# A change to a kernel

A Trainium2 kernel in raw Bass. Each change is traced through the code before it is run; then its result is given, and at the end why.

## The inputs

From the reference program:

~~~python
D_MODEL = 2048
BATCH = 1
SEQ = 256
DEPTH = 2
HEAD_DIM = 128
N_HEADS_A = D_MODEL // HEAD_DIM
N_KV_A = 4
ROT_DIM = HEAD_DIM // 4
IDX_HEADS = 16
IDX_DIM = 64
IDX_ROT = IDX_DIM // 4
TOPK_MAX = 256
N_HEADS_B = D_MODEL // HEAD_DIM
N_KV_B = 4
BLOCK_Q = 128
PLE_DIM = 256
ROPE_THETA = 500000.0
LN_EPS = 1e-5
N_A_LAYERS = DEPTH // 2
N_B_LAYERS = DEPTH - N_A_LAYERS
ALPHA = (2.0 * DEPTH) ** 0.25
BETA = (8.0 * DEPTH) ** -0.25
WIDTH_A = N_HEADS_A * HEAD_DIM
KVW_A = N_KV_A * HEAD_DIM
SPLITS_A = tuple(int(c) for c in np.cumsum([WIDTH_A, KVW_A, KVW_A, WIDTH_A, IDX_HEADS * IDX_DIM, IDX_DIM]))
COLS_A = WIDTH_A + 2 * KVW_A + WIDTH_A + IDX_HEADS * IDX_DIM + IDX_DIM + IDX_HEADS
WIDTH_B = N_HEADS_B * HEAD_DIM
KVW_B = N_KV_B * HEAD_DIM
DEPTH_2 = 1
MIX_WIDTH = D_MODEL
MLA_WIDTH = D_MODEL // 2
HGRN_WIDTH = MIX_WIDTH - MLA_WIDTH
MLA_HEADS = 8
MLA_V_DIM = MLA_WIDTH // MLA_HEADS
MLA_NOPE_DIM = 128
MLA_ROPE_DIM = 64
MLA_Q_RANK = D_MODEL // 4
N_MOD = 6
def setup_inputs(seed=0):
    out = dict(first_inputs(seed))
    for name, value in second_inputs(seed + 1).items():
        if name != "x":
            out[name + "_2"] = value
    return out
def setup_inputs(seed=0):
    import zlib
    import numpy as np
    out = dict(_drawn_inputs(seed))
    spreads = {}
    factors = {'b_mod_2': 3.718,
     'post_mix_g_2': 4.153,
     'pre_mlp_g_2': 4.052,
     'post_mlp_g_2': 4.531,
     'q_norm_g_2': 8.0,
     'kv_norm_g_2': 8.0,
     'hgrn_norm_g_2': 18.612,
     'hgrn_lb_logits_fwd_2': 4.75,
     'hgrn_lb_logits_bwd_2': 4.359}
    for name, (base, spread) in spreads.items():
        noise = np.random.default_rng([zlib.crc32(name.encode()), seed]).standard_normal(out[name].shape)
        drawn = base * np.exp(spread * noise) if base else spread * noise
        out[name] = __import__('jax').numpy.asarray(drawn.astype(out[name].dtype))
    for name, factor in factors.items():
        out[name] = (out[name] * factor).astype(out[name].dtype)
    return out
~~~

## The kernel

This version passes the check below. Parts that the changes do not touch are left out, as marked.

~~~python
from collections import defaultdict, namedtuple
from contextlib import ExitStack
import concourse.bass as bass
from concourse import mybir
F32 = mybir.dt.float32
F32R = mybir.dt.float32r
I32 = mybir.dt.int32
U8 = mybir.dt.uint8
ACT = mybir.ActivationFunctionType
ALU = mybir.AluOpType
AXX = mybir.AxisListType.X
P = 128
RB = 2
# ... lines 14 to 83 left out
    at, slots, counts, before = 0, [], [], []
# ... lines 85 to 95 left out
    return slots, counts, before, sorted((last[k], k) for k in range(4))
# ... lines 97 to 106 left out
class Lane:
# ... lines 108 to 110 left out
    def at(self, key="step"):
        return self.base.get(key, 0) + self.n[key]
# ... lines 113 to 120 left out
    def loop(self, count, per, body, first=0):
        if count == 1:
            body(first)
            return
        if count <= 0:
            return
        start = {k: self.at(k) for k in set(per) | set(self.n)}
        with self.eng.Fori(0, count) as i:
            self.base = {k: start[k] + i * per[k] if per.get(k) else start[k] for k in start}
            self.n = defaultdict(int)
            body(i + first if first else i)
            got = {k: n for k, n in self.n.items() if n}
            assert got == {k: n for k, n in per.items() if n}, f"a turn counts {got}"
        self.base = {}
        self.n = defaultdict(int, {k: start[k] + count * per.get(k, 0) for k in start})
def heads_three_deep(lane, per, turn, count, unroll):
# ... lines 137 to 146 left out
    lane.loop(turns, per, body)
# ... lines 148 to 152 left out
def crossed(x, half, flip=False):
# ... lines 154 to 156 left out
    return bass.AP(tensor=x.tensor, offset=x.offset + d, ap=[x.ap[0], [2 * half, x.ap[2][1] // (2 * half)], [plane + half, 2], [1, half]])
# ... lines 158 to 177 left out
def memory(nc, ctx, d, out):
# ... lines 179 to 183 left out
    def sem(name):
        return ctx.enter_context(nc.semaphore(name))
    arena = nc.alloc_sbuf_tensor("arena", [P, WORDS], F32)
    base = nc.lookup_mloc(arena).addr
    def at(name, word, shape, dt=F32):
        n = 1
        for x in shape[1:]:
            n *= x
        assert word + (n // 4 if dt == U8 else n) <= WORDS, (name, word + n)
        return nc.alloc_sbuf_tensor_at(name, shape, dt, offset=base + 4 * word)
    raw_words = 4 * 4 * 512
    raw_arena = nc.alloc_sbuf_tensor("raw", [P, 4, 2048], F32)
    raw_base = nc.lookup_mloc(raw_arena).addr
    m.raw = raw_arena
    def at_raw(name, word, shape, dt=F32):
        n = 1
        for x in shape[1:]:
            n *= x
        assert word + n <= raw_words, (name, word + n)
        return nc.alloc_sbuf_tensor_at(name, shape, dt, offset=raw_base + 4 * word)
    m.hi, m.lo = sb("w_high", [P, RING, 2048], F32R), sb("w_low", [P, RING, 2048], F32R)
    m.xh, m.xl = sb("x_high", [P, KT, T], F32R), sb("x_low", [P, KT, T], F32R)
    m.const = sb("const", [P, NCONST])
    m.ident, m.ones = m.const[:, C_IDENT:C_IDENT + P], m.const[:, C_ONES:C_ONES + P]
    m.tri, m.late, m.ge = (m.const[:, c:c + P] for c in (C_TRI, C_LATE, C_GE))
    m.cond = sb("cond_row", [P, D])
    m.modc = sb("mod_columns", [P, MOD_TILES])
    m.modr = sb("mod_rows", [64, P])
    m.brow = sb("mod_bias_rows", [64, P])
    m.m_krd = sb("m_k_rope_rows", [P, RB, P])
    m.cs = sb("cos_sin", [P, 2, RB, NROT])
    m.st = sb("stats", [P, RB, 4, 6])
    m.mv = sb("mean_var", [P, 2 * RB, 2])
    m.rstd = sb("rstd", [P, 2 * RB])
    m.msq = sb("mean_square", [P, 2 * RB])
    m.x_sq = sb("x_square_sums", [P, RB, 4])
    m.dummy = sb("credit_word", [P, 1])
    m.res = at("residual", 0, [P, RB, D])
    m.posi = at("positions_i", 4096, [P, 2 * RB], I32)
    m.posf = at("positions_f", 4104, [P, 2 * RB])
    m.ang = at("angles", 4112, [P, RB, NROT])
    m.turns = at("angle_turns", 4112 + 2 * NROT, [P, RB, NROT])
    m.rot = at("rotary_rates", 4112 + 4 * NROT, [P, NROT])
    m.x0t = at("x_t", 0, [P, KT, T])
    m.pa = at("proj_a", 4096, [P, RB, 6224])
    m.a_ikt = at("a_index_keys_t", 0, [P, T])
    m.a_ikd = at("a_index_keys_twice", 256, [P, RB, 2, IDX_D])
    m.a_bias = at("a_bias", 1024, [P, 384])
    m.a_bias0 = at("a_causal_bias", 1408, [P, 384])
# ... lines 233 to 241 stand in the diff
    m.a_qt = at("a_q_t", 16544, [P, 2, 2 * T])
    m.a_nm = at("a_neg_max", 3840, [P, NKV, RB, GROUP])
    m.a_sum = at("a_sum", 3872, [P, NKV, RB, GROUP])
    m.a_rs = at("a_inverse_sum", 3904, [P, NKV, RB, GROUP])
    m.row_g = at("row_g", 4096, [P, D])
    m.row_b = at("row_b", 6144, [P, D])
    m.ple_w = at("ple_w", 8192, [P, 2, D])
    m.ple_pt = at("ple_p_t", 12800, [P, 2, T])
    m.ple_s = at("ple_gate", 13312, [P, 2, RB, 512])
    m.pb = at("proj_b", 4096, [P, RB, 5120])
    m.b_kt = at("b_keys_t", 14336, [P, NKV, T])
    m.b_z11 = at("b_scores_11", 15360, [P, NH * HD])
    m.b_qt = at("b_q_t", 17408, [P, 2, 2 * T])
    m.c_g1 = at("c_row_gain", 4096, [P, D])
    m.c_sc = at("c_row_scale", 6144, [P, D])
    m.c_sh = at("c_row_shift", 15360, [P, D])
    m.c_h = at("c_normed", 10240, [P, RB, D])
    m.pf = at("proj_f", 0, [P, RB, 2048])
    m.pq = at("proj_hq", 4096, [P, RB, 1024])
    m.pg = at("proj_hg", 6144, [P, RB, 1024])
    m.pv = at("proj_hi", 8192, [P, RB, 1024])
    m.h_lf = at("h_log_f", 10240, [P, RB, 2048])
    m.h_l0 = at("h_bound_logits", 14336, [P, 2, 2, 1024])
    m.h_e = at("h_decay", 14336, [P, 2, 2, 4, T])
    m.h_t = at("h_one_minus", 20736, [P, RB, 512])
    m.h_at = at("h_weights_t", 20736, [P, 2, 4, P])
    m.h_lfh = at("h_log_f_high", 21760, [P, 2, RB, P], F32R)
    m.h_lfl = at("h_log_f_low", 22272, [P, 2, RB, P], F32R)
    m.m_rg = at("m_norm_rows", 23136, [P, QRANK + KVRANK])
    m.h_kt = at("h_k_t", 23904, [P, 2, T])
    m.h_qt = at("h_q_t", 24416, [P, T])
    m.h_ms = at("h_mean_sq", 24672, [P, RB, HH])
    m.h_r = at("h_rstd", 24688, [P, RB, HH])
    m.pm = at_raw("proj_mla", 3 * 2048, [P, RB, 832])
    m.h_ks = at_raw("h_k_sum", 3 * 2048 + 1664, [P, T])
    m.m_rope = at_raw("m_rope", 3 * 2048 + 1920, [P, 2, ROPE])
    m.h_kd = nc.alloc_sbuf_tensor_at("h_keys", [P, 2, 4, T], F32, offset=nc.lookup_mloc(m.cond).addr)
    m.mq = at("mla_q", 0, [P, RB, MH, 256])
    m.mkv = at("mla_kv", 10240, [P, RB, 2048])
# ... lines 281 to 316 left out
    m.res_d = nc.dram_tensor("residual_kept", (T, D), F32).ap()
    m.s_landed = [sem(f"quarter_landed_{j}") for j in range(4)]
    m.s_raw_used = sem("raw_used")
    m.s_w_high = sem("w_high")
    m.s_w_used = sem("w_used")
    m.s_x_high_ready = sem("x_high_ready")
    m.s_x_low_ready = sem("x_low_ready")
    m.s_y_ready = sem("y_ready")
    m.s_const_landed = sem("const_landed")
    m.s_cond_landed = sem("cond_landed")
    m.s_xt_landed = [sem(f"x_t_landed_{c}") for c in range(4)]
    m.s_x_landed = sem("x_landed")
    m.s_pos_landed = sem("pos_landed")
    m.s_rows_landed = sem("rows_landed")
    m.s_rows2_landed = sem("rows2_landed")
    m.s_gain_rows_landed = sem("gain_rows_landed")
    m.s_x_scale = sem("x_scale")
    m.s_x_gains = sem("x_gains")
    m.s_ple_landed = sem("ple_landed")
    m.s_res_stored = sem("res_stored")
    m.s_out_stored = sem("out_stored")
    m.s_cond_ready = sem("cond_ready")
    m.s_mod_turned = sem("mod_turned")
    m.s_mod_row = sem("mod_row")
    m.s_brow_landed = sem("brow_landed")
    m.s_mod_stored = sem("mod_stored")
    m.s_pool_step = sem("pool_step")
    m.s_act_step = sem("act_step")
    m.s_dve_step = sem("dve_step")
    m.s_pe_step = sem("pe_step")
    m.s_angles_ready = sem("angles_ready")
    m.s_sin_ready = sem("sin_ready")
    m.s_var_ready = sem("var_ready")
    m.s_std_ready = sem("std_ready")
    m.s_ple_full = sem("ple_full")
    m.s_ple_free = sem("ple_free")
    m.s_x4_ready = sem("x4_ready")
    m.s_mlp_done = sem("mlp_done")
    m.s_res2_landed = sem("res2_landed")
    m.s_a_ready = sem("a_ready")
# ... lines 357 to 363 stand in the diff
    m.s_a_relu = sem("a_relu")
    m.s_a_idx_done = sem("a_idx_done")
    m.s_a_roped = sem("a_roped")
    m.s_a_qtp = sem("a_qtp")
    m.s_a_qtc = sem("a_qtc")
    m.s_a_z = sem("a_z")
    m.s_a_zc = sem("a_z_copied")
    m.s_a_nmax = sem("a_nmax")
    m.s_a_p = sem("a_p")
    m.s_a_ptp = sem("a_ptp")
    m.s_a_ptc = sem("a_ptc")
    m.s_a_o = sem("a_o")
    m.s_a_ogr = sem("a_ogr")
    m.s_a_ogt = sem("a_ogt")
    m.s_a_xh = sem("a_xh")
    m.s_a_done = sem("a_done")
    m.s_b_k_t = sem("b_k_t")
    m.s_b_k_copied = sem("b_k_copied")
    m.s_b_qtp = sem("b_qtp")
    m.s_b_qtc = sem("b_qtc")
    m.s_b_z = sem("b_z")
    m.s_b_zc = sem("b_z_copied")
    m.s_b_abs = sem("b_abs")
    m.s_b_l = sem("b_l")
    m.s_b_spr = sem("b_softplus_ready")
    m.s_b_sfx = sem("b_sfx")
    m.s_b_a1 = sem("b_a1")
    m.s_b_ex = sem("b_ex")
    m.s_b_o = sem("b_o")
    m.s_b_ogr = sem("b_ogr")
    m.s_b_ogt = sem("b_ogt")
    m.s_b_xh = sem("b_xh")
    m.s_b_done = sem("b_done")
    m.s_m_ready = sem("m_ready")
    m.s_m_krt_t = sem("m_krt_t")
    m.s_m_krt_c = sem("m_krt_c")
    m.s_m_qtp = sem("m_qtp")
    m.s_m_qtc = sem("m_qtc")
    m.s_m_s = sem("m_s")
    m.s_m_nmax = sem("m_nmax")
# ... lines 404 to 410 left out
    m.s_m_done = sem("m_done")
# ... lines 412 to 465 left out
def logits(m, c):
    w = GROUP * HD
    return m.pa[:, 0, w * c:w * c + w].rearrange("p (h t) -> p h t", h=GROUP), m.a_l1[:, GROUP * c:GROUP * c + GROUP, :]
def sync_program(nc, sp, m, d, out):
    lane = Lane(sp, m.s_pe_step)
    def load_quarter(st, u, j, src):
        at = quarter_at(st, u, j)
# ... lines 473 to 480 left out
    def load_unit(name, u, after=()):
# ... lines 482 to 549 left out
    def unit_by_unit(name):
        for u in range(1 if name == "c_f" else 0, PLAN[name].units):
            load_unit(name, u)
            if (name, u) == ("c_f", 1):
                sp.wait_ge(m.s_w_used, 4 * PLAN["c_f"].g0 + 8)
                for dr in range(2):
                    bring(m.h_md_in[dr][:], d.spans[:, 9 * P * dr:9 * P * (dr + 1)].rearrange("p (b c) -> p b c", b=9), m.s_h_md_landed)
                for dr, lb in enumerate((d.lb_f, d.lb_b)):
                    for slot in range(2):
                        bring(m.h_l0[:, dr, slot, :], rows(lb[slot], 1024), m.s_h_rows)
    for name in ("c_f", "c_hq", "c_hi", "c_mla", "c_hg", "uq", "ukv"):
        unit_by_unit(name)
    sp.wait_ge(m.s_m_pmt, 3)
    unit_by_unit("c_oh")
    sp.wait_ge(m.s_h_am, 2 * HH)
    bring(m.cond[:], rows(d.c, D), m.s_cond_landed)
    unit_by_unit("c_om")
    def x_rows():
        sp.wait_ge(m.s_m_done, MH + 2)
        sp.wait_ge(m.s_mod_stored, 48)
        bring(m.x_ga[:], rows(m.mod_d[2 * D:3 * D], D), m.s_gain_rows_landed)
        bring(m.x_pg[:], rows(d.post_mix_g, D), m.s_gain_rows_landed)
        bring(m.x_g1[:], rows(d.pre_mlp_g, D), m.s_gain_rows_landed)
        bring(m.x_sc[:], rows(m.mod_d[4 * D:5 * D], D), m.s_gain_rows_landed)
        sp.wait_ge(m.s_res_stored, 16)
        bring(m.res[:], m.res_d.rearrange(tokens, p=P), m.s_res2_landed)
        bring(m.x_sh[:], rows(m.mod_d[3 * D:4 * D], D), m.s_rows2_landed)
    x_rows()
    mlp = PLAN["mlp"]
    for u in range(mlp.units):
        load_unit("mlp", u)
    sp.wait_ge(m.s_raw_used, RAW_LAST[0][0] + 5)
    sp.wait_ge(m.s_mod_stored, 64)
    bring(m.z_gm[:], rows(m.mod_d[5 * D:6 * D], D), m.s_rows2_landed)
    sp.wait_ge(m.s_raw_used, RAW_LAST[1][0] + 5)
    bring(m.z_pg[:], rows(d.post_mlp_g, D), m.s_rows2_landed)
    for c in range(4):
        sp.wait_ge(m.s_mlp_done, RB * c + RB)
        bring(out.rearrange(tokens, p=P)[:, :, 512 * c:512 * c + 512], m.res[:, :, 512 * c:512 * c + 512], m.s_out_stored)
    sp.wait_ge(m.s_out_stored, 64)
# ... lines 590 to 596 stand in the diff
            pool.wait_ge(credits[n - 1][0], 1)
        nc.gpsimd.memset(m.dummy[:], 0.0).then_inc(s, k)
# ... lines 599 to 611 stand in the diff
    pool.wait_ge(m.s_h_consts, 64)
    for rb in range(RB):
        pool.wait_ge(m.s_r_free[rb], 6)
        gate = m.pg[:, rb, :].rearrange("p (h e) -> p h e", h=HH)
        nc.gpsimd.tensor_tensor(gate, gate, m.h_ng[:].unsqueeze(1).broadcast_to((P, HH, HD)), ALU.mult).then_inc(m.s_h_gain, 1)
    pool.wait_ge(m.s_h_tr, HH)
    nc.gpsimd.memset(m.mq[:].rearrange("p r h e -> p (r h) e")[:, :, NOPE + ROPE:], 0.0).then_inc(m.s_m_pad, 1)
    pool.wait_ge(m.s_gain_rows_landed, 64)
    nc.gpsimd.tensor_tensor(m.x_pg[:], m.x_pg[:], m.x_ga[:], ALU.mult).then_inc(m.s_x_gains, 1)
    pool.wait_ge(m.s_x_scale, 1)
    nc.gpsimd.tensor_tensor(m.x_g1[:], m.x_g1[:], m.x_sc[:], ALU.mult).then_inc(m.s_x_gains, 1)
def scalar_program(nc, act, m, d):
    lane = Lane(act, m.s_act_step)
    def high(st, u, js=range(4), aside=None):
        n = st.kq * st.width
        for j in js:
            at = quarter_at(st, u, j)
            act.wait_ge(m.s_landed[RAW_SLOT[at]], 16 * RAW_COUNT[at])
            act.wait_ge(m.s_w_used, 4 * (st.g0 + u) + j + 5 - RING)
            act.activation(m.hi[:, slot(st, u, j), 0:n], m.raw[:, RAW_SLOT[at], 0:n], ACT.Copy).then_inc(m.s_w_high, 1)
            if aside:
                aside(j)
    def high_unit(name, u, js=range(4), aside=None):
        high(PLAN[name], u, js, aside)
    def product(st, i, k):
        act.wait_ge(m.s_w_used, 4 * (st.g0 + 2 * i + k) + 8)
        return m.g[:, 2 * k:2 * k + 2, 0:st.width]
    def mod_store(part, first, last):
        act.wait_ge(m.s_mod_row, part)
        act.dma_start(m.mod_d[P * first:P * last].rearrange("(c p) -> c p", p=P), m.modr[0:last - first, :]).then_inc(m.s_mod_stored, 16)
    def mod_bias(first, last):
        act.dma_start(m.brow[0:last - first, :], d.b_mod.rearrange("(c p) -> c p", p=P)[first:last, :]).then_inc(m.s_brow_landed, 16)
    def gemm(name, take, next_too=True, late=0, aside=None):
        st = PLAN[name]
        def by(u):
            return aside and (lambda j: aside(4 * u + j + 4 - RING))
        def turn(i):
            high_unit(name, 2 * i + 1, aside=by(2 * i))
            take(st, i, 0)
            high_unit(name, 2 * i + 2, aside=by(2 * i + 1))
# ... lines 652 to 657 left out
            if aside and late:
                for j in range(min(3, 4 - late), RING):
                    by(2 * i + 1)(j)
            take(st, i, 1)
            if next_too and not late:
                high_unit(st.next, 0, [3])
        gemm_turns(st, turn, tail)
    def keep(tile, col, func=ACT.Copy):
        def take(st, i, k):
            src = product(st, i, k)
            act.activation(tile[:, :, bass.ds(col + st.width * (2 * i + k), st.width)], src, func).then_inc(m.s_g_free[k], 1)
        return take
    def nothing(st, i, k):
        pass
    def high_columns(k0, uses):
        for q in range(uses):
            n = lane.n["T"]
            act.wait_ge(m.s_t_full[n % 2], n // 2 + 1)
            act.activation(m.xh[:, k0 + 2 * q:k0 + 2 * q + 2, :], m.t[:, n % 2, :].rearrange("p (k t) -> p k t", k=2), ACT.Copy)\
               .then_inc(m.s_x_high_ready, 1)
            lane.n["T"] += 1
    def std(n, columns=RB):
        act.wait_ge(m.s_var_ready, n)
        act.activation(m.rstd[:, 0:columns], m.msq[:, 0:columns], ACT.Sqrt).then_inc(m.s_std_ready, 1)
    for c in range(4):
        act.wait_ge(m.s_xt_landed[c], 16)
        act.activation(m.xh[:, 4 * c:4 * c + 4, :], m.x0t[:, 4 * c:4 * c + 4, :], ACT.Copy).then_inc(m.s_x_high_ready, 1)
        high_unit("a_idx", 0, [c])
    mod_bias(0, MODS_FIRST)
    act.wait_ge(m.s_cond_landed, 16)
    act.activation(m.cond[:], m.cond[:], ACT.Silu).then_inc(m.s_cond_ready, 1)
    act.wait_ge(m.s_angles_ready, 1)
    act.activation(m.cs[:, 0], m.turns[:], ACT.Sin).then_inc(m.s_sin_ready, 1)
    act.activation(m.cs[:, 1], m.ang[:], ACT.Sin).then_inc(m.s_sin_ready, 1)
    act.wait_ge(m.s_sin_ready, 2)
    gemm("a_idx", keep(m.pa, 5120))
    def index_aside(b):
        if b == KEYS_AT:
            act.wait_ge(m.s_a_ktp, 1)
            act.activation(m.a_ikt[:], m.u[:, 1, 0:T], ACT.Copy).then_inc(m.s_a_k_copied, 1)
        t = b - DOTS_AT
        if 0 <= t < IDX_PAIRS:
            for hh, bank in enumerate((m.t[:, 1, 0:384], m.u[:, 1, 0:384])):
                act.wait_ge(m.s_a_dots, t + 1)
                act.activation(m.a_rl[:, t % 2, hh], bank, ACT.Relu, scale=IDX_D ** -0.5 * IDX_H ** -0.5).then_inc(m.s_a_relu, 1)
        t = b - DOTS_AT + 1
        if 0 <= t < IDX_PAIRS:
            act.wait_ge(m.s_a_iqt, t + 1)
            act.activation(m.a_iqt[:, t % 2], m.t[:, 0, 0:T], ACT.Copy).then_inc(m.s_a_iqc, 1)
    gemm("a_qkv", keep(m.pa, 0), aside=index_aside)
    def exps(c):
        act.wait_ge(m.s_a_nmax, c + 1)
        lg0, lg1 = logits(m, c)
        for hh in range(GROUP):
            for rb, x in enumerate((lg0[:, hh], lg1[:, hh])):
                act.activation(x, x, ACT.Exp, bias=m.a_nm[:, c, rb, hh:hh + 1], accum_out=m.a_sum[:, c, rb, hh:hh + 1]).then_inc(m.s_a_p, 1)
    def a_scores_aside(b):
        if b == A_KEYS_AT:
            act.wait_ge(m.s_a_ktp, 2)
            act.activation(m.a_kt[:].rearrange("p (a k) t -> p a (k t)", a=2), m.t[:], ACT.Copy).then_inc(m.s_a_k_copied, 1)
        t = b - A_DOTS_AT
        if 0 <= t < PAIRS:
            act.wait_ge(m.s_a_z, t + 1)
            for hh, bank in enumerate((m.t[:, 1], m.u[:, 1])):
                h = HD * (2 * t + hh)
                act.activation(m.pa[:, 0, h:h + HD], bank[:, 0:HD], ACT.Copy, scale=HD ** -0.5).then_inc(m.s_a_zc, 1)
                act.activation(m.a_l1[:, 2 * t + hh], bank[:, HD:3 * HD], ACT.Copy, scale=HD ** -0.5).then_inc(m.s_a_zc, 1)
        t = b - A_DOTS_AT + 1
        if 0 <= t < PAIRS:
            act.wait_ge(m.s_a_qtp, t + 1)
            act.activation(m.a_qt[:, t % 2], m.t[:, 0, :], ACT.Copy).then_inc(m.s_a_qtc, 1)
        if b >= A_DOTS_AT + 4 and (b - A_DOTS_AT) % 2 == 0:
            exps((b - A_DOTS_AT) // 2 - 2)
    gemm("a_gate", keep(m.pa, 3072, ACT.Silu), late=2, aside=a_scores_aside)
    high_unit("a_out", 0, [2])
    def head_high(bank, h):
        return act.activation(m.xh[:, bass.ds(h, 1), :].rearrange("p k t -> p (k t)"), m.t[:, bank, T:2 * T], ACT.Copy)
    def group_high(c, transposed, done):
        act.wait_ge(transposed, c + 1)
        act.activation(m.xh[:, GROUP * c:GROUP * c + GROUP, :].rearrange("p (a k) t -> p a (k t)", a=2), m.pairs[c % 2][:], ACT.Copy).then_inc(done, 1)
    def probs_copied(c):
        for n in range(3):
            i = 3 * c + n
            act.wait_ge(m.s_a_ptp, i + 1)
# ... lines 742 to 774 left out
    def scores_aside(b):
# ... lines 776 to 779 left out
        if 0 <= t < PAIRS:
            act.wait_ge(m.s_b_z, t + 1)
            for hh, bank in enumerate((m.t[:, 1], m.u[:, 1])):
                h = HD * (2 * t + hh)
# ... lines 784 to 977 left out
        for rb in range(RB):
# ... lines 979 to 1001 left out
        for rb in range(RB):
# ... lines 1003 to 1040 left out
def vector_program(nc, dve, m, d):
    lane = Lane(dve, m.s_dve_step)
    stt = dve.scalar_tensor_tensor
# ... lines 1044 to 1057 left out
    def mod_tile(tile, at):
        dve.wait_ge(m.s_landed[RAW_SLOT[at]], 16 * RAW_COUNT[at])
        w = m.raw[:, RAW_SLOT[at], :]
        stt(w, w, 1.0, m.cond[:], ALU.mult, ALU.mult, accum_out=m.modc[:, tile:tile + 1]).then_inc(m.s_raw_used, 1)
    def mod_rows(part, first, last):
# ... lines 1063 to 1066 left out
        dve.tensor_tensor(m.modr[0:n, :], m.u[0:n, 0, 0:P], m.brow[0:n, :], ALU.add).then_inc(m.s_mod_row, 1)
# ... lines 1068 to 1104 left out
    def rope(x, heads, half, rates, rb, tmp, out=None):
# ... lines 1106 to 1109 left out
        for c in range(2):
            lane.did(dve.tensor_tensor(by[c], halves, view[c], ALU.mult))
        lane.sync()
        lane.did(dve.tensor_tensor(out[:, :, 0:half], by[0][:, :, 0, :], by[1][:, :, 1, :], ALU.subtract))
        lane.link(dve.tensor_tensor(out[:, :, half:2 * half], by[1][:, :, 0, :], by[0][:, :, 1, :], ALU.add))
# ... lines 1115 to 1118 left out
        for rb in range(RB):
            lane.did(dve.bn_aggr(m.mv[:, rb, :], m.st[:, rb, 0:n_chunks, :]))
        lane.sync()
    def mean_square():
        mean, var = m.mv[:, 0:RB, 0], m.mv[:, 0:RB, 1]
        lane.link(dve.tensor_tensor(m.msq[:, 0:RB], mean, mean, ALU.mult))
        stt(m.msq[:, 0:RB], m.msq[:, 0:RB], RMS_EPS, var, ALU.add, ALU.add).then_inc(m.s_var_ready, 1)
# ... lines 1126 to 1131 left out
                low_unit(following, 0, [3 if c else 2])
            low_columns(4 * c, 2)
    for c in range(4):
        k = slice(4 * c, 4 * c + 4)
        dve.wait_ge(m.s_x_high_ready, c + 1)
        dve.tensor_tensor(m.xl[:, k, :], m.x0t[:, k, :], m.xh[:, k, :].bitcast(F32), ALU.subtract).then_inc(m.s_x_low_ready, 1)
        lane.n["xh"] += 1
        low_unit("a_idx", 0, [c])
    dve.wait_ge(m.s_pos_landed, 48)
    lane.link(dve.tensor_copy(m.posf[:], m.posi[:]))
    na = ROT_A + ROT_I
    for rb in range(RB):
        lane.did(dve.tensor_scalar(m.ang[:, rb, 0:na], m.rot[:, 0:na], m.posf[:, rb:rb + 1], None, ALU.mult))
        lane.did(dve.tensor_scalar(m.ang[:, rb, na:], m.rot[:, na:], m.posf[:, RB + rb:RB + rb + 1], None, ALU.mult))
    lane.sync()
    lane.link(dve.tensor_scalar(m.turns[:], m.ang[:], 0.15915494309189535, ROUND, ALU.mult, ALU.add))
    lane.link(dve.tensor_scalar(m.turns[:], m.turns[:], ROUND, None, ALU.subtract))
    for part in (TWO_PI_HI, TWO_PI_MID, TWO_PI_LO):
        lane.link(stt(m.ang[:], m.turns[:], -part, m.ang[:], ALU.mult, ALU.add))
    lane.link(dve.tensor_scalar(m.ang[:], m.ang[:], -3.1415925, 3.1415925, ALU.max, ALU.min))
    lane.link(stt(m.turns[:], m.ang[:], -1.0, m.ang[:], ALU.mult, ALU.max))
    dve.tensor_scalar(m.turns[:], m.turns[:], -1.0, 1.5707963267948966, ALU.mult, ALU.add).then_inc(m.s_angles_ready, 1)
    dve.wait_ge(m.s_cond_ready, 1)
    gemm("a_idx")
    products_kept("a_idx")
    dve.wait_ge(m.s_sin_ready, 2)
    for rb in range(RB):
        rope(m.pa[:, rb, 5120:5120 + (IDX_H + 1) * IDX_D].rearrange("p (h e) -> p h e", e=IDX_D)[:, :, 0:2 * ROT_I], IDX_H + 1, ROT_I, ROT_A, rb, m.a_rope)
    dve.wait_ge(m.s_const_landed, 16)
    dve.memset(m.a_bias0[:, P:T], 0.0)
    dve.tensor_copy(m.a_bias0[:, 0:P], m.tri)
    lane.link(dve.tensor_copy(m.a_bias0[:, T:384], m.tri))
    dve.tensor_copy(m.a_score[:], m.a_bias0[:]).then_inc(m.s_a_ready, 1)
    dve.wait_ge(m.s_a_ready, 1)
    blocks = (slice(0, P), slice(P, 384))
    def index_aside(b):
        t, k = b - DOTS_AT, (b - DOTS_AT) % 2
        if 0 <= t < IDX_PAIRS:
            dve.wait_ge(m.s_a_relu, 2 * t + 2)
# ... lines 1171 to 1183 stand in the diff
            lane.sync()
            for rb in range(RB):
                lane.did(dve.match_replace(m.a_score[:, blocks[rb]], m.a_top[:, rb, :], m.a_score[:, blocks[rb]], TAKEN))
            lane.sync()
        if b == BEST_AT + ROUNDS:
            lane.link(dve.tensor_scalar(m.a_bias[:], m.a_score[:], -2e38, NEG, ALU.is_gt, ALU.mult))
            lane.link(dve.tensor_tensor(m.a_bias[:], m.a_bias[:], m.a_bias0[:], ALU.add))
    gemm("a_qkv", aside=index_aside)
    products_kept("a_qkv")
    for rb in range(RB):
        rope(m.pa[:, rb, 0:(NH + NKV) * HD].rearrange("p (h e) -> p h e", e=HD)[:, :, 0:2 * ROT_A], NH + NKV, ROT_A, 0, rb, m.a_rope)
    dve.memset(m.a_nm[:], 0.0).then_inc(m.s_a_roped, 1)
    dve.wait_ge(m.s_a_roped, 1)
    def biased(c):
        dve.wait_ge(m.s_a_zc, 4 * (2 * c + 2))
        lg0, lg1 = logits(m, c)
        for lg, first, last in ((lg0, 0, P), (lg1, P, 384)):
            lane.did(dve.tensor_tensor(lg, lg, m.a_bias[:, first:last].unsqueeze(1).broadcast_to((P, GROUP, last - first)), ALU.add))
        lane.sync()
        lane.did(dve.tensor_reduce(m.a_nm[:, c, 0], lg0, AXX, ALU.max, negate=True))
        dve.tensor_reduce(m.a_nm[:, c, 1], lg1, AXX, ALU.max, negate=True).then_inc(m.s_a_nmax, 1)
    def a_scores_aside(b):
        if 2 <= b - A_DOTS_AT <= 2 * NKV and (b - A_DOTS_AT) % 2 == 0:
            biased((b - A_DOTS_AT) // 2 - 1)
    gemm("a_gate", late=2, aside=a_scores_aside)
    low_unit("a_out", 0, [2])
    def head_low(bank, h):
        xl, xh = (x[:, bass.ds(h, 1), :].rearrange("p k t -> p (k t)") for x in (m.xl, m.xh))
        return dve.tensor_tensor(xl, m.t[:, bank, T:2 * T], xh.bitcast(F32), ALU.subtract)
    def group_low(c, high_ready, done):
        dve.wait_ge(high_ready, c + 1)
        xl, xh = (x[:, GROUP * c:GROUP * c + GROUP, :].rearrange("p (a k) t -> p a (k t)", a=2) for x in (m.xl, m.xh))
        dve.tensor_tensor(xl, m.pairs[c % 2][:], xh.bitcast(F32), ALU.subtract).then_inc(done, 1)
    def a_gated(c):
        dve.wait_ge(m.s_a_p, 2 * GROUP * (c + 1))
        lane.link(dve.reciprocal(m.a_rs[:, c], m.a_sum[:, c]))
        dve.wait_ge(m.s_a_o, c + 1)
        for hh in range(GROUP):
            h, g = slice(HD * hh, HD * hh + HD), 3072 + HD * (GROUP * c + hh)
            for rb in range(RB):
                ins = stt(m.a_og[:, c % 2, rb, h], m.pairs[c % 2][:, rb, h], m.a_rs[:, c, rb, hh:hh + 1], m.pa[:, rb, g:g + HD], ALU.mult, ALU.mult)
                if (hh, rb) != (GROUP - 1, RB - 1):
# ... lines 1226 to 1237 left out
    def norm_and_embed(name_out, name_ple, layer):
        def add(st, i, k):
# ... lines 1240 to 1243 left out
            stt(m.res[:, :, chunk(u)], m.res[:, :, chunk(u)], ALPHA, m.g[:, 2 * k:2 * k + 2, :], ALU.mult, ALU.add).then_inc(m.s_g_free[k], 1)
# ... lines 1245 to 1247 left out
        gemm(name_out, add, late=2)
        lane.sync()
        spread(4)
        dve.tensor_scalar(m.msq[:, 0:RB], m.mv[:, 0:RB, 1], LN_EPS, None, ALU.add).then_inc(m.s_var_ready, 1)
        dve.wait_ge(m.s_rows_landed, 32 * (layer + 1))
        inverse_std(layer + 1)
        def layer_normed(c):
            x = [m.res[:, rb, chunk(c)] for rb in range(RB)]
            for rb in range(RB):
                lane.did(stt(x[rb], x[rb], m.mv[:, rb, 0:1], m.row_g[:, chunk(c)], ALU.subtract, ALU.mult))
            lane.sync()
            for rb in range(RB):
                stt(x[rb], x[rb], m.rstd[:, rb:rb + 1], m.row_b[:, chunk(c)], ALU.mult, ALU.add).then_inc(m.s_y_ready, 1)
# ... lines 1261 to 1263 left out
        def embed(st, i, k):
# ... lines 1265 to 1269 left out
            if (layer, u) == (1, 2):
                dve.wait_ge(m.s_rows2_landed, 48)
                lane.did(stt(m.c_g1[:], m.c_sc[:], 1.0, m.c_g1[:], ALU.add, ALU.mult))
            dve.wait_ge(m.s_g_free[k], s + 2)
            dve.wait_ge(m.s_ple_full, 4 * layer + u + 1)
            dve.tensor_tensor(m.ple_s[:, k], m.ple_s[:, k], m.u[:], ALU.mult).then_inc(m.s_ple_free, 1)
            dve.wait_ge(m.s_ple_free, 4 * layer + u + 2)
            ins = dve.tensor_tensor(x, x, m.ple_s[:, k], ALU.add)
# ... lines 1278 to 1293 left out
    def masked(c):
        dve.wait_ge(m.s_b_zc, 4 * (2 * c + 2))
        z01, z2 = scores(m, c)
        for z in (z01[:, 0], z2):
            z = z.rearrange("p (h t) -> p h t", h=GROUP)
            lane.did(dve.tensor_tensor(z, z, m.late.unsqueeze(1).broadcast_to((P, GROUP, P)), ALU.add))
        lane.sync()
    def magnitudes(c):
        for out, z in zip((m.b_sp[c], m.b_sp2[c]), scores(m, c)):
            stt(out[:], z, -1.0, z, ALU.mult, ALU.min).then_inc(m.s_b_abs, 1)
    def softplus(c):
        dve.wait_ge(m.s_b_l, 2 * c + 2)
        for out, z in zip((m.b_sp[c], m.b_sp2[c]), scores(m, c)):
            stt(out[:], z, 0.0, out[:], ALU.max, ALU.add).then_inc(m.s_b_spr, 1)
# ... lines 1308 to 1312 left out
    def gate_group(c):
        dve.wait_ge(m.s_b_o, c + 1)
        g = 3072 + GROUP * HD * c
        dve.tensor_tensor(m.b_og[:, c % 2], m.pairs[c % 2][:], m.pb[:, :, g:g + GROUP * HD], ALU.mult).then_inc(m.s_b_ogr, 1)
# ... lines 1317 to 1349 left out
    def normed(x, gain, shift, out, following):
        def scaled(c):
            for rb in range(RB):
                lane.did(stt(out[:, rb, chunk(c)], x[:, rb, chunk(c)], m.rstd[:, rb:rb + 1], gain[:, chunk(c)], ALU.mult, ALU.mult))
            lane.sync()
            o = out[:, :, chunk(c)]
            dve.tensor_tensor(o, o, shift[:, chunk(c)].unsqueeze(1).broadcast_to((P, RB, 512)), ALU.add).then_inc(m.s_y_ready, 1)
# ... lines 1357 to 1363 left out
    def forget_gates(u):
# ... lines 1365 to 1368 left out
        lane.link(dve.tensor_scalar(m.h_t[:], f, -1.0, 1.0, ALU.mult, ALU.add))
        lane.link(dve.tensor_tensor(m.h_t[:], m.h_t[:], bound, ALU.mult))
        dve.tensor_tensor(f, f, m.h_t[:], ALU.add).then_inc(m.s_h_fr, 1)
# ... lines 1372 to 1400 left out
    def decayed(h, group):
        dve.wait_ge(m.s_h_ex, 4 * h + 2 * group + 2)
        for l in range(4):
# ... lines 1404 to 1406 left out
            lane.did(dve.tensor_tensor(keys, crossed(m.h_kt[:], half), crossed(e, half), ALU.mult))
            ins = dve.tensor_tensor(crossed(e, half, True), queries, crossed(e, half, True), ALU.mult)
# ... lines 1409 to 1415 left out
    def heads_slot(n):
# ... lines 1417 to 1425 left out
        if h < HH and s == 0:
            dve.wait_ge(m.s_h_k1, h + 1)
            dve.tensor_tensor(m.h_ks[:], m.h_kt[:, 0], m.h_kt[:, 1], ALU.add).then_inc(m.s_h_kc, 1)
# ... lines 1429 to 1444 left out
    def mla_norm(n):
        if n == MLA_STD_SLOT - 1:
# ... lines 1447 to 1456 left out
            lane.link(dve.tensor_tensor(m.msq[:], m.mv[:, :, 0], m.mv[:, :, 0], ALU.mult))
            stt(m.msq[:], m.msq[:], RMS_EPS, m.mv[:, :, 1], ALU.add, ALU.add).then_inc(m.s_var_ready, 1)
        if n == MLA_STD_SLOT + 1:
            inverse_std(4, 2 * RB)
            for s, n0 in parts:
                for rb in range(RB):
                    ins = stt(m.pm[:, rb, s], m.pm[:, rb, s], m.rstd[:, n0 + rb:n0 + rb + 1], m.m_rg[:, s], ALU.mult, ALU.mult)
# ... lines 1464 to 1489 left out
    def h_mean_squares(heads, n):
        dve.wait_ge(m.s_h_sq, RB * n)
        dve.tensor_scalar(m.h_ms[:, :, heads], m.h_ms[:, :, heads], 1.0 / HD, RMS_EPS, ALU.mult, ALU.add).then_inc(m.s_h_ms1, 1)
# ... lines 1493 to 1495 left out
    def h_normed(first, last):
        for h in range(first, last):
            e = slice(HD * h, HD * h + HD)
            for rb in range(RB):
                ins = stt(m.pq[:, rb, e], m.pq[:, rb, e], m.h_r[:, rb, h:h + 1], m.pg[:, rb, e], ALU.mult, ALU.mult)
# ... lines 1501 to 1525 left out
    for rb in range(RB):
# ... lines 1527 to 1533 left out
    def mla_slot(n):
        h, odd = divmod(n - MLA_FIRST_SLOT, 2)
        if 0 <= h < MH and odd:
            dve.wait_ge(m.s_m_s, h + 1)
            lane.link(dve.tensor_reduce(m.m_nm[:, h % 2], m.t[:, 1, :].rearrange("p (r s) -> p r s", r=RB), AXX, ALU.max, negate=True))
            dve.tensor_scalar(m.m_nm[:, h % 2], m.m_nm[:, h % 2], mscale, None, ALU.mult).then_inc(m.s_m_nmax, 1)
        if 0 <= h - 1 < MH and odd:
# ... lines 1541 to 1544 left out
            for rb in range(RB):
                ins = dve.tensor_scalar(m.m_og[:, rb], m.u[:, 1, P * rb:P * rb + P], m.m_rs[:, c % 2, rb:rb + 1], None, ALU.mult)
# ... lines 1547 to 1549 left out
        if 0 <= h - 2 < MH and not odd:
            c = h - 2
            dve.wait_ge(m.s_m_xh, c + 1)
            dve.tensor_tensor(m.xl[:, c, :], m.u[:, 1, T:2 * T], m.xh[:, c, :].bitcast(F32), ALU.subtract).then_inc(m.s_m_done, 1)
# ... lines 1554 to 1561 left out
    def add_mix(b):
# ... lines 1563 to 1565 left out
        dve.tensor_tensor(x, x, m.g[:, 2 * k:2 * k + 2, :], ALU.add).then_inc(m.s_g_free[k], 1)
# ... lines 1567 to 1589 left out
    def mix_gain(c):
        x = m.mix[:, :, chunk(c)]
        lane.did(dve.tensor_tensor(x, x, m.x_pg[:, chunk(c)].unsqueeze(1).broadcast_to((P, RB, 512)), ALU.mult))
# ... lines 1593 to 1608 left out
    for c in range(4):
        for rb in range(RB):
            x = m.res[:, rb, chunk(c)]
            stt(x, m.mix[:, rb, chunk(c)], m.rstd[:, rb:rb + 1], x, ALU.mult, ALU.add).then_inc(m.s_x_added, 1)
    low_unit("mlp", 0, [1])
    dve.wait_ge(m.s_x_sq, 2 * 4)
    lane.link(dve.tensor_reduce(m.msq[:, 0:RB], m.x_sq[:], AXX, ALU.add))
    dve.tensor_scalar(m.msq[:, 0:RB], m.msq[:, 0:RB], 1.0 / D, RMS_EPS, ALU.mult, ALU.add).then_inc(m.s_var_ready, 1)
# ... lines 1617 to 1630 left out
    def hidden_quarter(q, last):
        for k in range(8):
# ... lines 1633 to 1644 left out
            if k >= 4:
                if last and k == 7:
                    dve.wait_ge(m.s_rows2_landed, 96)
                    lane.link(dve.tensor_tensor(m.z_pg[:], m.z_pg[:], m.z_gm[:], ALU.mult))
# ... lines 1649 to 1653 left out
                ins = dve.tensor_tensor(y, y, products, ALU.add) if q else dve.tensor_copy(y, products)
# ... lines 1655 to 1659 left out
    def gain_chunk(c):
        y = m.y[:, :, chunk(c)]
        lane.did(dve.tensor_tensor(y, y, m.z_pg[:, chunk(c)].unsqueeze(1).broadcast_to((P, RB, 512)), ALU.mult))
# ... lines 1663 to 1669 left out
    for c in range(4):
        for rb in range(RB):
            x = m.res[:, rb, chunk(c)]
            stt(x, m.y[:, rb, chunk(c)], m.rstd[:, rb:rb + 1], x, ALU.mult, ALU.add).then_inc(m.s_mlp_done, 1)
def tensor_program(nc, pe, m, d):
    lane = Lane(pe, m.s_pe_step)
# ... lines 1676 to 1694 left out
    def gemm(name, after=None, first=None, aside=None):
# ... lines 1696 to 1714 left out
    def blocks(b, src):
# ... lines 1716 to 1719 left out
    def columns(x, uses, y_total=0, per_chunk=0):
        base = lane.n["y"]
        for q in range(uses):
# ... lines 1723 to 1725 left out
            blocks(b, lambda kt, rb: x[:, rb, T * q + P * kt:T * q + P * kt + P])
        lane.n["y"] += y_total
    def arriving(x, y_total, per_chunk):
        def go(st):
            n, y = lane.n["T"], lane.n["y"]
            pe.wait_ge(m.s_g_free[0], st.s0 // 2 + 1)
            def arrive(c):
                if per_chunk:
                    pe.wait_ge(m.s_y_ready, y + per_chunk * (c + 1))
                for q in (2 * c, 2 * c + 1):
                    blocks(bank_for_columns(), lambda kt, rb: x[:, rb, T * q + P * kt:T * q + P * kt + P])
# ... lines 1737 to 1739 left out
                    pe.wait_ge(m.s_t_free[b], (n + 2 * c + 2 + 1 - b) // 2 + 1)
                quarter(st, 0, c, 0, 4 * c, c == 0, c == 3, middle=(lambda: arrive(c + 1)) if c < 3 else None)
            lane.n["y"] += y_total
        return go
    def columns_split():
        n = lane.n["T"]
        for b in range(2):
            pe.wait_ge(m.s_t_free[b], (n + 1 - b) // 2 + 1)
    def pieces(dst, src, n, sem):
        for a in range(n):
            ins = pe.transpose(dst(a), src(a), m.ident)
        ins.then_inc(sem, 1)
    def first_columns(st):
        pe.wait_ge(m.s_g_free[0], st.s0 // 2 + 1)
        for j in range(4):
            pe.wait_ge(m.s_x_low_ready, j + 1)
            quarter(st, 0, j, 0, 4 * j, j == 0, j == 3)
    gemm("a_idx", None, first_columns)
    pe.wait_ge(m.s_const_landed, 16)
    def keys(src, col0, banks):
        for kv in range(NKV):
            for rb in range(RB):
                c = T * (kv % 2) + P * rb
                ins = pe.transpose(banks[:, kv // 2, c:c + P], src[:, rb, col0 + HD * kv:col0 + HD * kv + HD], m.ident)
        return ins
    def index_aside(b):
        if b == KEYS_AT:
            pe.wait_ge(m.s_a_ready, 1)
            pe.wait_ge(m.s_a_k_t, 2)
            pieces(lambda rb: m.u[:, 1, P * rb:P * rb + P], lambda rb: m.a_ikd[:, rb].rearrange("p a e -> p (a e)"), RB, m.s_a_ktp)
        t = b - DOTS_AT
        if 0 <= t < IDX_PAIRS:
            pe.wait_ge(m.s_a_iqc, t + 1)
            if t:
                pe.wait_ge(m.s_a_relu, 2 * t)
            for hh, bank in enumerate((m.t[:, 1], m.u[:, 1])):
                e = slice(IDX_D * hh, IDX_D * hh + IDX_D)
                pe.matmul(bank[:, 0:P], m.a_iqt[e, t % 2, 0:P], m.a_ikt[e, 0:P], start=True, stop=True)
                ins = pe.matmul(bank[:, P:384], m.a_iqt[e, t % 2, P:T], m.a_ikt[e, :], start=True, stop=True)
# ... lines 1779 to 1788 stand in the diff
            pe.wait_ge(m.s_a_relu, 2 * IDX_PAIRS)
            pe.wait_ge(m.s_a_roped, 1)
            keys(m.pa, 2048, m.t).then_inc(m.s_a_ktp, 1)
        t = b - A_DOTS_AT
        if 0 <= t < PAIRS:
            pe.wait_ge(m.s_a_qtc, t + 1)
            if t:
                pe.wait_ge(m.s_a_zc, 4 * t)
            for hh, bank in enumerate((m.t[:, 1], m.u[:, 1])):
                kv, q = (2 * t + hh) // GROUP, m.a_qt[:, t % 2, T * hh:T * hh + T]
                pe.matmul(bank[:, 0:P], q[:, 0:P], m.a_kt[:, kv, 0:P], start=True, stop=True)
                ins = pe.matmul(bank[:, P:384], q[:, P:T], m.a_kt[:, kv, :], start=True, stop=True)
            ins.then_inc(m.s_a_z, 1)
        t = b - A_DOTS_AT + 1
        if 0 <= t < PAIRS:
            if t == 0:
                pe.wait_ge(m.s_a_k_copied, 2)
            query_pieces(m.pa, 0, t, m.s_a_qtp)
    def query_pieces(proj, q0, t, transposed):
        def src(a):
            q = q0 + HD * (2 * t + a // 2)
            return proj[:, a % 2, q:q + HD]
        pieces(lambda a: m.t[:, 0, P * a:P * a + P], src, 4, transposed)
    gemm("a_gate", aside=a_scores_aside)
    gate = PLAN["a_gate"]
    def probs_transposed(c):
        pe.wait_ge(m.s_a_p, 2 * GROUP * (c + 1))
        lg0, lg1 = logits(m, c)
        for n, (lg, first) in enumerate(((lg0, 0), (lg1, 0), (lg1, P))):
            i = 3 * c + n
            if i < 4:
                pe.wait_ge(m.s_g_free[i // 2], (gate.s0 + gate.units) // 2 + 1)
            else:
                pe.wait_ge(m.s_a_ptc, i - 3)
            pieces(lambda hh: m.g[:, i % 4, P * hh:P * hh + P], lambda hh: lg[:, hh, first:first + P], GROUP, m.s_a_ptp)
    def attend_group(c, probs, v, ready, split, done):
        pe.wait_ge(*ready)
        if c >= 2:
            pe.wait_ge(split, c - 1)
        banks = m.pairs[c % 2]
        for hh in range(GROUP):
            h = slice(HD * hh, HD * hh + HD)
# ... lines 1831 to 1834 left out
    def group_columns(c, og, gated, transposed):
        pe.wait_ge(gated, c + 1)
        pieces(lambda a: m.pairs[c % 2][:, a // 4, P * (a % 4):P * (a % 4) + P],
               lambda a: og[:, c % 2, a % 2, HD * (a // 2):HD * (a // 2) + HD], 2 * GROUP, transposed)
    def a_attend(c):
        v = [m.pa[:, s, 2560 + HD * c:2560 + HD * c + HD] for s in range(RB)]
# ... lines 1841 to 1862 left out
    def norm_and_embed(name_out, name_ple, layer, first):
        gemm(name_out, None, first)
        pe.wait_ge(m.s_ple_landed, 32 * (layer + 1))
        def embed(u):
            pe.wait_ge(m.s_ple_free, 4 * layer + u + 1)
            for rb in range(RB):
                for k in range(2):
                    ins = pe.matmul(m.u[:, rb, :], m.ple_pt[:, k, P * rb:P * rb + P], m.ple_w[:, k, bass.ds(512 * u, 512)],
# ... lines 1871 to 1882 left out
    pe.wait_ge(m.s_ple_free, 5)
    mod_turn(0, MODS_FIRST)
    kvq = PLAN["b_kvq"]
    def scores_aside(b):
# ... lines 1887 to 1892 left out
        if 0 <= t < PAIRS:
# ... lines 1894 to 1896 left out
            for hh, bank in enumerate((m.t[:, 1], m.u[:, 1])):
                kv, q = (2 * t + hh) // GROUP, m.b_qt[:, t % 2, T * hh:T * hh + T]
# ... lines 1899 to 1942 left out
    pe.wait_ge(m.s_ple_free, 9)
# ... lines 1944 to 1971 left out
    def heads_slot(n):
        h, s = divmod(n, 6)
        p = h - 1
        if h < HH and s == 0:
# ... lines 1976 to 1981 left out
            pieces(lambda a: m.u[:, 1, P * a:P * a + P], lambda a: m.pf[:, a % 2, 1024 * (a // 2) + HD * h:1024 * (a // 2) + HD * h + HD], 4, m.s_h_tr)
# ... lines 1983 to 2062 left out
    for rb in range(RB):
# ... lines 2064 to 2069 left out
    def head_columns(q):
        pe.wait_ge(m.s_y_ready, h_y + q + 1)
        blocks(bank_for_columns(), lambda kt, rb: m.pq[:, rb, T * q + P * kt:T * q + P * kt + P])
# ... lines 2073 to 2090 left out
    def mla_slot(n):
        if n == 0:
# ... lines 2093 to 2097 left out
            pieces(lambda rb: m.u[:, 1, P * rb:P * rb + P], lambda rb: m.m_krd[:, rb], RB, m.s_m_krt_t)
            for c, bank in enumerate((m.t[:, 0], m.t[:, 1], m.u[:, 0], m.u[:, 1])):
                if c == 3:
                    pe.wait_ge(m.s_m_krt_c, 1)
                pieces(lambda a: bank[:, P * a:P * a + P],
                       lambda a: m.mkv[:, a % 2, (NOPE + VD) * (2 * c + a // 2):(NOPE + VD) * (2 * c + a // 2) + NOPE], 4, m.s_m_ktp)
        h, odd = divmod(n - MLA_FIRST_SLOT, 2)
        if 0 <= h < MH and not odd:
            pe.wait_ge(m.s_m_ktc, 4)
            pieces(lambda a: m.t[:, 0, P * a:P * a + P], lambda a: m.mq[:, a % 2, h, P * (a // 2):P * (a // 2) + P], 4, m.s_m_qtp)
        if 0 <= h - 1 < MH and not odd:
            pe.wait_ge(m.s_m_p, 2 * h)
            pieces(lambda a: m.u[:, 0, P * a:P * a + P], lambda a: m.m_lg[:, a // 2, P * (a % 2):P * (a % 2) + P], 4, m.s_m_ptp)
        if 0 <= h - 2 < MH and not odd:
            pe.wait_ge(m.s_m_ogr, h - 1)
            pieces(lambda rb: m.u[:, 1, T + P * rb:T + P * rb + P], lambda rb: m.m_og[:, rb], RB, m.s_m_ogt)
# ... lines 2114 to 2120 left out
        if 0 <= h - 1 < MH and odd:
            c = h - 1
            pe.wait_ge(m.s_m_ptc, c + 1)
            if c:
                pe.wait_ge(m.s_m_done, c + 2)
# ... lines 2126 to 2139 left out
        for rb in range(RB):
# ... lines 2141 to 2145 left out
    for b in range(8):
# ... lines 2147 to 2149 left out
        if j == 0:
            pe.wait_ge(m.s_m_done, 4 + 4 * u + 2)
        pe.wait_ge(m.s_raw_used, quarter_at(om, u, j) + 5)
        for rb in range(RB):
# ... lines 2154 to 2161 left out
    def hidden_columns(q, k):
        pe.wait_ge(m.s_g_free[k % 2], mlp.s0 // 2 + 4 * q + k // 2 + 2)
        for half in range(2):
            b = (t0 + half) % 2
            pe.wait_ge(m.s_t_free[b], (t0 + half) // 2 + 4 * q + k + 1)
            blocks(b, lambda kt, rb: m.ur[:, k % 2, rb, T * half + P * kt:T * half + P * kt + P])
# ... lines 2168 to 2213 left out
def packed(inputs):
# ... lines 2215 to 2218 left out
    def pieces(w, width):
        k = w.reshape(w.shape[0] // P, P, 4, width).transpose(2, 1, 0, 3)
        return k.reshape(1, 4, P, -1)
# ... lines 2222 to 2225 left out
    out = {
# ... lines 2227 to 2233 left out
        "uq": pieces(inputs["w_uq_2"][0], 384), "ukv": pieces(inputs["w_ukv_2"][0], 512),
# ... lines 2235 to 2290 left out
~~~

## The check

Each version is built for the chip and then run in the instruction-level simulator with its race detector on. The run must end, and the outputs must be finite and agree with the reference within bounds. A version can fail by a data race, a semaphore race, a deadlock, NaN or inf, wrong values, a read of memory that it has not written, or a refusal by the build. The simulator fills memory that was never written with NaN and refuses most reads of bytes that still belong to an earlier tile. The race detector takes semaphore waits and drains, with what follows from them, as order. Queue order serves between TensorE's matmuls and transposes, except in the row-tile case below; on another engine it does not order a compute instruction's write after an earlier compute instruction's read, whatever the distance. It also counts as data races, when nothing orders them, two engines on one PSUM bank and 32-partition quadrant, reads included; two matmuls from different row tiles of one tiling mode into one bank and quadrant; and two Pool instructions in which different Q7 cores both read or both write the same 16 partitions, the cores being counted from each operand's start partition. A wait on an engine's compute instruction covers its earlier compute instructions. Most reads of SBUF or PSUM bytes last written under another tensor's name are refused, padding included.

## Change 1, to the kernel above

~~~diff
--- before.py
+++ after.py
@@ -233,9 +233,7 @@
     m.a_score = at("a_index_score", 1792, [P, 384])
     m.a_top = at("a_top8", 2176, [P, 2, 8])
     m.a_rope = at("a_rope", 2192, [P, 2, 20 * 2 * ROT_A])
-    m.a_iqs = at("a_index_q", 2192, [P, 2, RB, P])
     m.a_iqt = at("a_index_q_t", 2704, [P, 2, T])
-    m.a_iws = at("a_index_w", 16544, [P, 2, RB, 2])
     m.a_rl = at("a_index_relu", 16552, [P, 2, 2, 384])
     m.a_kt = at("a_keys_t", 0, [P, NKV, T])
     m.a_l1 = at("a_logits_1", 18432, [P, NH, 2 * HD])
@@ -357,7 +355,6 @@
     m.s_a_k_t = sem("a_k_t")
     m.s_a_ktp = sem("a_ktp")
     m.s_a_k_copied = sem("a_k_copied")
-    m.s_a_iq = sem("a_iq")
     m.s_a_iqt = sem("a_iqt")
     m.s_a_iqc = sem("a_iqc")
     m.s_a_dots = sem("a_dots")
@@ -590,7 +587,7 @@
 def pool_program(nc, pool, m, d):
     lane = Lane(pool, m.s_pool_step)
     credits = [(m.s_raw_used, 4), (m.s_w_used, 4), (m.s_mod_stored, 16),
-               (m.s_m_done, 2), (m.s_a_idx_done, 2), (m.s_ple_free, 1)]
+               (m.s_m_done, 2), (m.s_ple_free, 1)]
     credits += [(s, 1) for s in m.s_g_free + m.s_t_free]
     for n, (s, k) in enumerate(credits):
         if n:
@@ -599,13 +596,6 @@
     pool.wait_ge(m.s_a_ready, 1)
     nc.gpsimd.tensor_copy(m.a_ikd[:, :, 0, :], m.pa[:, :, 6144:6208]).then_inc(m.s_a_k_t, 1)
     nc.gpsimd.tensor_copy(m.a_ikd[:, :, 1, :], m.pa[:, :, 6144:6208]).then_inc(m.s_a_k_t, 1)
-    def index_pair(i):
-        for k in range(2):
-            t = 2 * i + k
-            pool.wait_ge(m.s_a_idx_done, t + 1)
-            nc.gpsimd.tensor_copy(m.a_iws[:, k], m.pa[:, :, bass.ds(6208 + 2 * t, 2)]).then_inc(m.s_a_iq, 1)
-            nc.gpsimd.tensor_copy(m.a_iqs[:, k], m.pa[:, :, bass.ds(5120 + P * t, P)]).then_inc(m.s_a_iq, 1)
-    lane.loop(4, {}, index_pair)
     pool.wait_ge(m.s_h_md_landed, 32)
     for dr in range(2):
         nc.gpsimd.tensor_copy(m.h_md[:, dr], m.h_md_in[dr][:]).then_inc(m.s_h_md, 1)
@@ -1171,13 +1161,13 @@
             for hh in range(2):
                 for rb in range(RB):
                     s = m.a_score[:, blocks[rb]]
-                    ins = stt(s, m.a_rl[:, k, hh, blocks[rb]], m.a_iws[:, k, rb, hh:hh + 1], s, ALU.mult, ALU.add)
+                    ins = stt(s, m.a_rl[:, k, hh, blocks[rb]], m.pa[:, rb, 6208 + 2 * t + hh:6209 + 2 * t + hh], s, ALU.mult, ALU.add)
                     if (hh, rb) != (1, 1):
                         lane.did(ins)
                 if hh == 0:
                     lane.sync()
             ins.then_inc(m.s_a_idx_done, 1)
-            dve.wait_ge(m.s_a_idx_done, t + 3)
+            dve.wait_ge(m.s_a_idx_done, t + 1)
         if BEST_AT <= b < BEST_AT + ROUNDS:
             for rb in range(RB):
                 lane.did(dve.max(m.a_top[:, rb, :], m.a_score[:, blocks[rb]]))
@@ -1779,10 +1769,9 @@
             ins.then_inc(m.s_a_dots, 1)
         t = b - DOTS_AT + 1
         if 0 <= t < IDX_PAIRS:
-            pe.wait_ge(m.s_a_iq, 2 * t + 2)
             if t == 0:
                 pe.wait_ge(m.s_a_k_copied, 1)
-            pieces(lambda rb: m.t[:, 0, P * rb:P * rb + P], lambda rb: m.a_iqs[:, t % 2, rb], RB, m.s_a_iqt)
+            pieces(lambda rb: m.t[:, 0, P * rb:P * rb + P], lambda rb: m.pa[:, rb, 5120 + P * t:5120 + P * t + P], RB, m.s_a_iqt)
     gemm("a_qkv", aside=index_aside)
     def a_scores_aside(b):
         if b == A_KEYS_AT:
~~~

### Trace

1. Hunks in order.
   - Memory: drops `m.a_iqs` (word 2192) and `m.a_iws` (word 16544). `a_rope`, `a_iqt` and `a_rl` keep their addresses.
   - Semaphores: drops `s_a_iq`.
   - Pool credits: drops the pair `(m.s_a_idx_done, 2)`.
   - Pool body: drops `index_pair`, which waited on `s_a_idx_done`, copied weights and queries out of `m.pa`, and incremented `s_a_iq`.
   - Vector: the scalar operand becomes `m.pa[:, rb, 6208 + 2*t + hh : ...]`, and the closing wait goes from `t + 3` to `t + 1`.
   - Tensor: drops the wait on `s_a_iq`. The transposes read `m.pa[:, rb, 5120 + P*t : ...]` directly into `m.t[:, 0]`.

2. Count of `s_a_idx_done`. Before: credit 2, plus one per pair, so after pair t the value is t+3. Now it starts at 0, and pair 0 gives 1, pair 3 gives 4, pair 7 gives 8. The Vector wait `t + 1` matches each of these. The printed waits on this semaphore were Pool's and Vector's. Pool's are gone, so nothing printed waits for a value that cannot arrive.

3. Credit chain. Each memset of `m.dummy` waits for the previous entry to be at least 1. With the entry gone, `s_ple_free` is preceded by a wait on `s_m_done` at 1 or more, which its credit of 2 gives. The chain still orders the dummy writes.

4. Does the data in `pa` 5120:6224 exist when it is read? ScalarE writes it with `keep(m.pa, 5120)`. Vector passes `products_kept("a_idx")`, ropes 17 heads of 64 (5120 to 6208), and then increments `s_a_ready`. TensorE waits for `s_a_ready` at `KEYS_AT`, and transpose t=0 waits for `s_a_k_copied` 1, which follows `s_a_ktp`, which follows `s_a_ready`. The roped queries are therefore visible. Columns 6208 to 6223 (16 weights) are read at 6208+2t+hh, at most 6208+14+1 = 6223, inside the 6224 columns. That closes with `dve.wait_ge(m.s_a_ready, 1)` and the earlier product wait.

5. Are those columns overwritten meanwhile? `gemm("a_qkv", keep(m.pa, 0))` fills 0:3072 and `a_gate` fills 3072:5120. The rope after `a_qkv` touches 0 to (16+4)*128 = 2560. None of them reaches 5120.

6. Operand legality. A fp32 [128,128] slice of SBUF is a legal transpose input, just as the `query_pieces` slices of `pa` are. A [P,1] fp32 slice is a legal pointer scalar, which the Trainium skill (VectorE, scalar operands) describes as a per-partition value. All operands start at partition 0. No problem here.

7. `m.t[:, 0]` and `a_iqt`. At transpose t TensorE overwrites `m.t[:, 0]`, read by ScalarE's copy t-1. In the same aside TensorE has just waited `s_a_iqc` ≥ t for dots t-1. ScalarE's copy t overwrites `a_iqt[:, t%2]`, read by dots t-2. TensorE issued those before transpose t, and `s_a_iqt` t+1 covers earlier ones. Both remain ordered without Pool.

8. What did the removed block's waits also order? `a_rl` has two slots. ScalarE writes `m.a_rl[:, t % 2, hh]` after `act.wait_ge(m.s_a_dots, t + 1)` only. Vector reads slot t%2 in its `stt`. For t=2 ScalarE overwrites slot 0, read by Vector for t=0. The old chain: Pool's copy for t=2 waited `s_a_idx_done` ≥ 3, which is credit 2 plus pair 0. TensorE's transpose 2 waited `s_a_iq` ≥ 6, ScalarE's copy followed by `s_a_iqt`, dots 2 by `s_a_iqc`, and the relu by `s_a_dots` 3. So the write came after Vector's pair 0.

9. Is that chain still there? New chain to relu 2: `s_a_dots` 3, from dots 2. Dots 2 waits `s_a_iqc` 3 and `s_a_relu` 4. `s_a_iqc` 3 comes from `s_a_iqt` 3, and transpose 2 now has no wait of its own. `s_a_relu` 4 is ScalarE's own relus 0 and 1. No link in it is a Vector instruction. For t=4 against pair 2, and t=7 against pair 5, the links are the same.

10. Could the surrounding GEMM supply the order? ScalarE's aside is `4*u + j + 4 - RING` beside the conversion of quarter Q = 4(u+1)+j, so b = Q-RING. That conversion waits `s_w_used` ≥ Q+5-RING; with credit 4, quarter b is finished. Quarter b needs Vector's low part of b, so Vector work issued before low(b) is covered. If Vector places its asides as ScalarE does, aside(b) follows low(b+RING), and low(b) covers only asides up to b-RING-1. With RING 3 that is t-4, and even with RING 2 it is t-3. The needed one is t-2.

11. Could raw-slot recycling help? There are four raw slots, so conversion of Q implies about low(Q-4) done. With Q = b+RING and RING 3 that comes no closer to pair t-2 than step 10. Vector's `gemm` body and the value of RING are among the omitted lines, so a tighter placement of the aside cannot be excluded. The printed lines show no such link.

12. Is the access pair a real hazard? Pair 0's `stt` reads `a_rl[:, 0, ...]` after `s_a_relu` ≥ 2. Relu 2 may run while Vector is still on pair 0 or on low parts. They are different engines on the same bytes, at words 16552 to 17319, and the new Vector wait `t + 1` holds back only Vector itself.

13. `a_qt` at 16544 overlaps `a_rl`. ScalarE's first `a_qt` copy waits `s_a_qtp`, after TensorE's `s_a_roped`, which Vector sets after all pairs. That reuse is ordered.

14. Weighing: counts, data sources, bounds and PSUM reuse close. The remaining fault is the lost back-pressure from Vector's `a_rl` reads to ScalarE's next writes of that slot. The values may still come out right, so the race detector would be the first to object. The forecast is a data race on `a_index_relu`. The doubt is how the omitted Vector GEMM interleaves its asides.

Verdict before the run: it fails with a data race (chance of passing: 27 in 100).

### Result

The version failed with a data race.

~~~text
RaceCondition: Single-core race (core 0)
WRITE(a_index_relu_65) without proper synchronization with prior op READ(a_index_relu_65) which is DVE instruction #61, but this WRITE is only synchronized with DVE instructions through #58.
Prior Instruction I-3335 : DVE TensorScalarPtr wait:S[a_relu]>=2 out=[dt.float32@a_index_score_61_set:[[384, 128], [1, 128]]] in=[dt.float32@a_index_relu_65_set:[[1536, 128], [1, 128]], dt.float32@proj_a_56_set+6208:[[12448, 128], [1, 1]], dt.float32@a_index_score_61_set:[[384, 128], [1, 128]]] op0=AluOpType.mult reverse0=False op1=AluOpType.add reverse1=False apply_transpose=False is_tensor_scalar_addr=False is_scalar_tensor_tensor=True is_tensor_tensor_scan=False negate_second_output=False  update:S[dve_step]++1
Current Instruction I-1285 : ACT Activation wait:S[a_dots]>=3 out=[dt.float32@a_index_relu_65_set:[[1536, 128], [1, 384]]] in=[dt.float32@transposed_set+512:[[1024, 128], [1, 384]], 0, 0.03125, 0] func=ActivationFunctionType.Relu  update:S[a_relu]++1
~~~

## Trying a fix

Step 8 finds this fault: DVE #61 is pair 0's read of `a_index_relu`, the write after `a_dots` 3 is relu 2, and order stops at #58. Removing `index_pair` lost it. ScalarE must wait for pair t-2, `s_a_idx_done` at t-1, where the slot is rewritten.

~~~diff
--- before.py
+++ after.py
@@ -688,4 +688,6 @@
         t = b - DOTS_AT
         if 0 <= t < IDX_PAIRS:
+            if t >= 2:
+                act.wait_ge(m.s_a_idx_done, t - 1)
             for hh, bank in enumerate((m.t[:, 1, 0:384], m.u[:, 1, 0:384])):
                 act.wait_ge(m.s_a_dots, t + 1)
~~~

Without the credit, pair t-2 leaves `s_a_idx_done` at t-1, so both relus of pair t follow its last read. The increments, all on Vector's `stt`, stay in order. The removed chain already held relu t behind pair t-2, so no new deadlock cycle appears. Transposes and `a_iqt` keep their other waits; a dependency in an omitted line remains the small risk. Chance of passing: 93 in 100.

The patched version passed the check.

The run confirms that with the ScalarE wait no race is reported and the version ends within the checked bounds; the patched version was not run on a chip. The patch cures the fault and adds only the order that slot reuse needs. It gives up no part of the change: `index_pair`, both staging tiles and `s_a_iq` stay gone. The relus of pair t can no longer overlap Vector's pair t-2, which the kernel before the change did not allow either.

## Why change 1 failed

The deciding rule comes from the check: waits make order, and a write of a reused slot must be ordered after the other engine's earlier read. Pool's copies supplied that order before the change, as a side effect of pacing the queries. The Trainium skill's architecture overview calls unsynced concurrent access by parallel engines a real hazard. A chip could therefore overwrite the scores' inputs early; not run.

The trace in hindsight. The forecast was right, and by the real cause. Steps 8, 9 and 12 decided it, and they hold.

Steps 10 and 11 rested on left-out lines: the value of `RING`, and where Vector's `gemm` places its asides. The result settles that doubt for this pair of accesses, since nothing in those lines ordered the write after the read.

To carry over. When a change removes instructions together with their waits, list every wait that left with them and recheck each reused slot downstream: its next write must still be ordered after its last read, here trip t after trip t-2, even where that tile is not touched by the diff.
